# A change to a kernel

A Trainium2 kernel in Tile for eight cores. Each change is traced through the code before it is run; then its result is given, and at the end why.

## The inputs

From the reference program:

~~~python
D_MODEL = 1024
BATCH = 1
SEQ = 512
DEPTH = 2
N_META = 16
ATT_BLOCK = 128
ATT_HEADS = 16
ATT_HEAD_DIM = 64
DN_HEADS = 8
DN_HEAD_DIM = 128
DN_CONV = 4
DN_CHUNK = 64
FFN_DIM = 2816
FFN_CONV = 3
N_ATTN_LAYERS = (DEPTH + 1) // 2
N_DN_LAYERS = DEPTH // 2
ATT_HD = ATT_HEADS * ATT_HEAD_DIM
DN_HD = DN_HEADS * DN_HEAD_DIM
ATT_IN = 4 * ATT_HD + ATT_HEADS
DN_IN = 4 * DN_HD + 2 * DN_HEADS
EPS = 1e-6
NEG = -1e30
kernel_name = "fox_gdn_hybrid_trunk"
_drawn_inputs = setup_float32
def setup_float32(seed: int = 0) -> dict:
    key = jax.random.key(0)
    ks = jax.random.split(key, 24)
    D = D_MODEL
    nrm = lambda k, shape, s: jax.random.normal(k, shape, jnp.float32) * s
    gain = lambda k, shape: 1.0 + 0.1 * jax.random.normal(k, shape, jnp.float32)
    dt = jnp.exp(jax.random.uniform(ks[12], (N_DN_LAYERS, DN_HEADS), jnp.float32,
                                    np.log(1e-3), np.log(1e-1)))
    return {
        "x": nrm(ks[0], (BATCH, SEQ, D), 1.0),
        "meta_tokens": nrm(ks[1], (N_META, D), 1.0),
        "norm_mix_pre": gain(ks[2], (DEPTH, D)),
        "norm_mix_post": gain(ks[3], (DEPTH, D)),
        "norm_ffn_pre": gain(ks[4], (DEPTH, D)),
        "norm_ffn_post": gain(ks[5], (DEPTH, D)),
        "attn_w_in": nrm(ks[6], (N_ATTN_LAYERS, D, ATT_IN), D ** -0.5),
        "attn_b_forget": jax.random.uniform(ks[7], (N_ATTN_LAYERS, ATT_HEADS), jnp.float32, 2.0, 6.0),
        "attn_q_norm": gain(ks[8], (N_ATTN_LAYERS, ATT_HEAD_DIM)),
        "attn_k_norm": gain(ks[9], (N_ATTN_LAYERS, ATT_HEAD_DIM)),
        "attn_w_out": nrm(ks[10], (N_ATTN_LAYERS, ATT_HD, D), ATT_HD ** -0.5),
        "dn_w_in": nrm(ks[11], (N_DN_LAYERS, D, DN_IN), D ** -0.5),
        "dn_conv": nrm(ks[13], (N_DN_LAYERS, DN_CONV, 3 * DN_HD), DN_CONV ** -0.5),
        "dn_a_log": jnp.log(jax.random.uniform(ks[14], (N_DN_LAYERS, DN_HEADS), jnp.float32, 1.0, 16.0)),
        "dn_dt_bias": dt + jnp.log(-jnp.expm1(-dt)),
        "dn_o_norm": gain(ks[15], (N_DN_LAYERS, DN_HEAD_DIM)),
        "dn_w_out": nrm(ks[16], (N_DN_LAYERS, DN_HD, D), DN_HD ** -0.5),
        "ffn_w_up": nrm(ks[17], (DEPTH, D, 2 * FFN_DIM), D ** -0.5),
        "ffn_conv": nrm(ks[18], (DEPTH, FFN_CONV, 2 * FFN_DIM), FFN_CONV ** -0.5),
        "ffn_w_down": nrm(ks[19], (DEPTH, FFN_DIM, D), FFN_DIM ** -0.5),
    }
def setup_float32(seed=0):
    import zlib
    import numpy as np
    out = dict(_drawn_inputs(seed))
    spreads = {}
    factors = {}
    for name, (base, spread) in spreads.items():
        noise = np.random.default_rng([zlib.crc32(name.encode()), seed]).standard_normal(out[name].shape)
        drawn = base * np.exp(spread * noise) if base else spread * noise
        out[name] = __import__('jax').numpy.asarray(drawn.astype(out[name].dtype))
    for name, factor in factors.items():
        out[name] = (out[name] * factor).astype(out[name].dtype)
    return out
def setup_inputs():
    return {k: jnp.asarray(v).astype(jnp.bfloat16) for k, v in setup_float32(0).items()}
~~~

## The kernel

This version passes the check below. Parts that the changes do not touch are left out, as marked.

~~~python
import contextlib
from concourse import bass, mybir
F32 = mybir.dt.float32
I32 = mybir.dt.int32
BF = mybir.dt.bfloat16
AF = mybir.ActivationFunctionType
OP = mybir.AluOpType
AX = mybir.AxisListType
G = [list(range(8))]
EPS = 1e-6
NEG = -1e30
RK, RA, RB = 1.59495378e9, -2.25330471, 2.28251846
DBG = None
REC = None
MANUAL = ("PE", "Activation", "DVE")
NWARM = 84
ORDER = """
x0 wm x0 co p1 x1 qkB1 wm*2 x0 wm*2 ga vB wm*2 x1 x0 qkA0 x1*2 wm*2 x1 wm prA0f x0 co vA wm qkB0 p1 qkA1 qkA0 in
qkA1 wm x1 atB1 vA*2 wm atA0 vB p1 wm qkB0 x0 qkA1 vB qkA0 wm pvB qkA1*2 qkA0 atB0 p1 in vA pvA qkB1 qkB0 qkA0 qkA1
qkB0 vB qkB1*2 re in qkB0 wm qkB1 vA*2 prB1m vA*2 vB qkB0 atB1 atB0 prB0m vB vA*2 ga prA0m wm*2 atB0 vB atB1 atA1 wm
vA atB0 qkA0 atA1*3 prA1f atB1 wm atA0 vB atB0*2 wm vB*2 atA0 atB1*2 atA0 scA wm ga vB ga*2 wm atB1 atB0 atB1 atB0
wm ga*2 vB qkB1 wm ga chB atB1 ga atB1 atA0 atB1 atB0 atA0 atB0*2 atA1*2 wm*2 atA0 wm pa atA0 atB0 wm upB0 atA1 atB0
wm*2 atA0*2 atB0 upA0 atB0 atA1 atA0 atA1 atB1 atA0 atB1 atA1 atB0 atA1 atA0 atB0 atB1 atA0 atA1 pvA atA1 atB0 re
atB0 pa atA1 pvA*2 atB1*2 atB0*2 atB1 wm atB1*2 pvA*3 atB1 pa atB1 atB0 atB1 co atB0 pvA atB1 pvA atB0 dnB1 pa atB1
pvB pvA pvB*3 prA0m pvB prA0m pa prA0m*2 re fiB prA0m pvB*2 prA0m*2 pvB prA0m pa pvB*2 re prA0m*2 re prA0m pvB
poA0m*2 prB0m poA0m prB0m poA0m*2 scB poA0m prB0m dnB0 prB0m dnA0 prB0m*3 poA0m prB0m pa prB0m poA0m*2 prB0m poA0m
prB0m poB0m prB1f poB0m wm poA0m co wm poB0m poA0m wm pa wm poB0m poA0m wm*2 pa poB0m poA0m pa poA0m poB0m poA0m
poB0m*2 chA wm poA0m poB0m poA0m wm upA0 poB0m upA0 poB0m*4 wm upA0 poB0m*3 upA0*4 prA1m upA0*3 poB0m frB wm co upA0
upB0 upA0*2 upB0*2 upA0 upB0 pa dnA0 co dnA0*8 co upB0*3 prB0f dnA0 upB0 co dnA0 prA0f*4 upB0 poA0f upB0 poA0f frA
poA0f*6 upB0*2 wm poA0f wm upB0 poA0f upB0 poA0f*5 upB0 poA0f pa dnB0*6 poA0f*2 frA dnB0*2 wm*2 in frA*2 dnB0 deA*2
dnB0 frA*3 dnB0 prB0f deA prB0f cvA1 prB0f*2 poB0f cvA1 poB0f*2 cvA1 deA poB0f*2 cvA1 poB0f deA chA poB0f*2 deA chA
wm chA poB0f wm frA chA cvA0 poB0f*2 frA upB1 chA cvA2 poB0f cvA0 poB0f chA poB0f*3 frA cvA2 frA wm fiA chA poB0f wm
chA wm cvA0 wm poB0f chA*2 frB*2 cvA2 deA cvA0 frB*2 deB*2 chA*2 deB chA deB chA deB frB chA deB chA frB deB chA frB
deB chA cvB1 cvA2 vqA chA deB cvB1 vqA pa deA wm cvB1 vqA*3 cvB1 chA deB*3 chB vqA chB*2 chA chB frB chA pa chA deB
upA1 chB cvB0 chA chB vqA chA cvB0 vqA chA scA cvB0 chB scA*3 chB scA*2 wm scA*2 chB frB chB cvB0 cvB2 scA cvB2 wm
scA chB*2 scA*2 wm chB scA deB chB*5 wm prA1m cvB2 vqB chB prA1m cvB2 prA1m chB vqB prA1m vqB*2 chB prA1m vqB*2
prA1m chB prA1m dnA1 prA1m*2 vqB prA1m*2 poA1m chB*2 poA1m*2 vqB wm chB*2 poA1m*3 scB wm*2 scB poA1m wm scB*2 poA1m
scB*2 poA1m scB*6 frB poA1m wm*2 poA1m scB poA1m wm scB wm*4 poA1m scB prB1m*3 poA1m prB1m*3 poA1m prB1m*2 poA1m wm
prB1m poA1m prB1m poA1m prB1m poB1m upA1 poB1m*4 upA1 wm poB1m*4 wm upA1 poB1m*2 upA1 poB1m upA1 poB1m upA1 poB1m*2
upA1 poB1m upA1*2 poB1m*2 upB1 upA1*3 upB1 wm upA1 dnA1*5 upB1*8 dnA1 upB1*3 dnA1 upB1 dnA1 dnB1*4 dnA1 dnB1*2 dnA1
dnB1 dnA1 dnB1 prA1f*4 dnB1 wm x1 frB wm poA1f*2 wm poA1f*2 wm dnB1 poA1f dnB1 prB1f*2 poA1f*3 prB1f*2 poB1f poA1f
fiA poB1f*2 wm*2 fiA poB1f wm*6 poB1f*5 wm fiB*2
"""
def input_shard_spec():
    return {}
class Sched:
    def __init__(self, nc):
        self.nc = nc
        self.tasks, self.events, self.pe, self.dve, self.now = {}, {}, 0.0, 0.0, 0.0
        self.log, self.cur = [], None
    def spawn(self, name, gen, rank=5, t=None):
        assert name not in self.tasks, name
        self.tasks[name] = [self.now if t is None else t, (rank, len(self.tasks)), gen, None, self.cur]
    def set(self, name, after=0.0):
        self.events[name] = self.now + after
        if REC is not None:
            REC["ev"][name] = self.cur
    def step(self, name):
        task = self.tasks[name]
        if task[2] is None or (task[3] is not None and task[3] not in self.events):
            return False
        if task[3] is not None:
            task[0] = max(task[0], self.events[task[3]])
        start = max(task[0], self.pe)
        self.now = task[0]
        self.cur = (name, sum(k == name for k, _ in self.log))
        n0 = len(self.nc.cur_bb.bb.instructions) if REC is not None else 0
        try:
            y = next(task[2])
        except StopIteration:
            y = None
        if REC is not None:
            REC["steps"].append((self.cur, task[3], task[4], [i.name for i in list(self.nc.cur_bb.bb.instructions)[n0:]]))
        self.log.append((name, y))
        task[3] = None
        if y is None:
            task[2] = None
        elif isinstance(y, str) or isinstance(y[0], str):
            task[3] = y
        else:
            pe, lat, dve = y if len(y) == 3 else (*y, 0.0)
            t = task[0]
            if pe:
                self.pe = t = start + pe
            if dve:
                self.dve = max(t, self.dve) + dve
            task[0] = (max(t, self.dve) if dve and lat else t) + lat
        return True
    def run(self, order):
        late = []
        for name in order:
            late.append(name)
            again = True
            while again:
                again = False
                for name in late:
                    if name in self.tasks and self.step(name):
                        late.remove(name)
                        again = True
                        break
# ... lines 101 to 114 left out
def pec(n, cols):
    return n * max(cols, 64) / 2300
class Half:
    def __init__(self, s, c0, L, C, blocks, b0):
        self.s, self.c0, self.L, self.C = s, c0, L, C
        self.n = L // 8
        self.blocks = blocks
        self.b0 = b0
        self.nc = -(-L // C)
        self.ct = [min(C, L - i * C) for i in range(self.nc)]
    def __repr__(self):
        return self.s
HA = Half("A", 0, 256, 128, [128, 128], 0)
HB = Half("B", 256, 272, 96, [96, 96, 80], 2)
HS = [HA, HB]
BS = [0, 128, 256, 352, 448, 528]
def kernel(tc, ins, outs):
# ... lines 132 to 134 left out
    V, P = nc.vector, nc.gpsimd
# ... lines 136 to 138 left out
        def _run(f, *a, **k):
            i = f(*a, **k)
            A_.last = A_.last[-5:] + [i]
            return i
        @staticmethod
        def activation(*a, **k):
            return A_._run(nc.scalar.activation, *a, **k)
        @staticmethod
        def copy(*a, **k):
            return A_._run(nc.scalar.copy, *a, **k)
        @staticmethod
        def mul(*a, **k):
            return A_._run(nc.scalar.mul, *a, **k)
    def dump(name, ap):
        if DBG is None:
            return
        d = nc.dram_tensor("dbg_" + name, list(ap.shape), ap.dtype)
        nc.sync.dma_start(out=d[:], in_=ap)
        DBG[name] = "dbg_" + name
    paced = []
    SYNC = mybir.DependencyInfo(mybir.DependencyClass.Sync, mybir.DependencyReason.DATA)
    held, hold = [], []
    def sync(out, in_):
        if hold:
            held.append(lambda: nc.sync.dma_start(out=out, in_=in_))
            return None
        return nc.sync.dma_start(out=out, in_=in_)
    def load(out, in_, depth=2):
        if hold:
            held.append(lambda: load(out, in_, depth))
            return None
        d = nc.sync.dma_start(out=out, in_=in_)
        if len(paced) >= depth:
            tc.add_manual_dep(d.ins, paced[-depth].ins.name, SYNC, reason="pace")
        paced.append(d)
        return d
    NOSYNC = mybir.DependencyInfo(mybir.DependencyClass.NoSync, mybir.DependencyReason.DATA)
    epoch = {"load": None, "users": []}
    SETS = {AF.Ln: ("natural_log_exp_and_others",), AF.Tanh: ("exp_and_others", "gelu_apprx_tanh_and_others"),
            AF.Exp: ("natural_log_exp_and_others", "exp_and_others"), AF.Gelu_apprx_tanh: ("gelu_apprx_tanh_and_others",)}
    def table(name):
        if epoch.get("name") == name:
            return
        i = nc.scalar.preload_act_table_set(name)
        for u in epoch["users"] + A_.last + ([epoch["load"]] if epoch["load"] is not None else []):
            tc.add_manual_dep(i.ins, u.ins.name, NOSYNC, reason="table")
        epoch["load"], epoch["users"], epoch["name"] = i, [], name
    def act(out, in_, func, **k):
        if epoch.get("name") not in SETS[func]:
            table(SETS[func][0])
        i = nc.scalar.activation(out, in_, func, **k)
        tc.add_manual_dep(i.ins, epoch["load"].ins.name, NOSYNC, reason="table")
        epoch["users"].append(i)
        return i
    with (
# ... lines 194 to 198 left out
    ):
        ep_c = tc.sbuf_pool(name="ep", bufs=1)
        ep = ep_c.__enter__()
        def ps(shape=None, dt=F32):
            return pp.tile(shape or [128, 512], dt, name="ps", tag="ps", bufs=8)
        def mm(o, l, r, s=True, e=True):
            return nc.tensor.matmul(o, l, r, start=s, stop=e)
        def tmp(shape, dt, name, tag=None, bufs=2):
            early = name[:2] in ("xn", "rq", "lf", "ch", "nc", "PT", "os", "mx", "mn") or name in ("sq", "rc")
            return (ep if early else sp).tile(shape, dt, name=name, tag=tag or name, bufs=bufs)
        x = ins["x"][0]
        meta = ins["meta_tokens"]
        xr = ep.tile([64, 1024], BF, name="xr")
        mt = ep.tile([16, 1024], BF, name="mt")
        w0 = wp.tile([128, 8, 516], BF, name="w0")
        win = ins["attn_w_in"][0].rearrange("(k p) c -> p k c", p=128)
        ident = cp.tile([128, 128], BF, name="ident")
        V.memset(ident[:], 1.0)
        P.affine_select(out=ident[:], in_=ident[:], pattern=[[-1, 128]], compare_op=OP.is_equal, fill=0.0, base=0, channel_multiplier=1)
        prm1 = cp.tile([16, 128], BF, name="prm1")
        prmq = cp.tile([2, 128], BF, name="prmq")
        prm2 = cp.tile([49, 128], BF, name="prm2")
        bfr = cp.tile([1, 2], BF, name="bfr")
        bf2 = cp.tile([1, 2], BF, name="bf2")
        fcr = cp.tile([12, 352], BF, name="fcr")
        dcr = cp.tile([4, 3, 128], BF, name="dcr")
# ... lines 225 to 229 left out
        for s in range(4):
            if s == 2:
                hold.append(1)
            load(w0[:, :, s * 128:(s + 1) * 128], win[:, :, bass.ds(pid * 128 + 1024 * s, 128)], 4)
            if s == 1:
                for j, n in enumerate(["attn_q_norm", "attn_k_norm"]):
                    nc.sync.dma_start(out=prmq[j:j + 1, :].rearrange("o (h d) -> o h d", h=2),
                                        in_=ins[n][0:1, :].unsqueeze(1).to_broadcast([1, 2, 64]))
                nc.sync.dma_start(out=bfr[:, 0:2], in_=ins["attn_b_forget"][0:1, bass.ds(pid * 2, 2)])
                nc.sync.dma_start(out=w0[:, :, 512:514], in_=win[:, :, bass.ds(pid * 2 + 4096, 2)])
        def load_params():
            for j, n in enumerate(["norm_mix_post", "norm_ffn_pre", "norm_ffn_post"]):
                sync(out=prm2[j * 16:j * 16 + 16, :], in_=ins[n].rearrange("l (k p) -> (l k) p", p=128))
            sync(out=prm2[48:49, :], in_=ins["dn_o_norm"][0:1, :])
            sync(out=bf2[:, 0:1], in_=ins["dn_a_log"][0:1, bass.ds(pid, 1)])
            sync(out=bf2[:, 1:2], in_=ins["dn_dt_bias"][0:1, bass.ds(pid, 1)])
            for l in range(2):
                for gu in range(2):
                    r = (l * 2 + gu) * 3
                    sync(out=fcr[r:r + 3, :], in_=ins["ffn_conv"][l][:, bass.ds(pid * 352 + gu * 2816, 352)])
            sync(out=dcr[:], in_=ins["dn_conv"][0].rearrange("t (s c) -> t s c", s=3)[:, :, bass.ds(pid * 128, 128)])
        def load_wo(l, src):
            t = wp.tile([128, 8, 1024], BF, name=f"wo{l}", tag="wo")
            src = src.rearrange("(k p) n -> p k n", p=128)
            for k in range(8):
                load(t[:, k], src[:, k])
            return t
        load_params()
        cat = nc.dram_tensor("cat", [128, 1024], BF)
        sync(out=cat[0:16, :], in_=meta[:, :])
        sync(out=cat[16:128, :].rearrange("(r a) c -> r a c", a=16), in_=x[0:224, :].rearrange("(r b a) c -> r b a c", b=2, a=16)[:, 1])
        xo = [ep.tile([H.n, 1024], BF, name=f"xo{H.s}") for H in HS]
# ... lines 262 to 265 left out
        def load_up(l):
            t = wp.tile([128, 8, 704], BF, name=f"up{l}")
            src = ins["ffn_w_up"][l].rearrange("(k p) c -> p k c", p=128)
            for k in range(0, 8, 2):
                for gu in range(2):
                    load(t[:, k:k + 2, gu * 352:gu * 352 + 352], src[:, k:k + 2, bass.ds(pid * 352 + gu * 2816, 352)])
            return t
        def load_down(l):
            t = wp.tile([128, 3, 1024], BF, name=f"down{l}")
            for m in range(3):
                n = 128 if m < 2 else 96
                load(t[0:n, m], ins["ffn_w_down"][l][bass.ds(pid * 352 + m * 128, n), :])
            return t
        up0 = load_up(0)
        dw0 = load_down(0)
        w1 = wp.tile([128, 8, 512], BF, name="w1")
        win1 = ins["dn_w_in"][0].rearrange("(k p) c -> p k c", p=128)
        wba = wp.tile([128, 8, 2], BF, name="wba")
# ... lines 284 to 290 left out
        blk64 = cp.tile([128, 128], BF, name="blk64")
        V.memset(blk64[:], 0.0)
        V.memset(blk64[0:64, 0:64], 1.0 / 64)
        V.memset(blk64[64:128, 64:128], 1.0 / 64)
        warm = cp.tile([128, 512], BF, name="warm")
        V.memset(warm[:], 0.0)
        onesD = cp.tile([128, 128], BF, name="onesD")
        V.memset(onesD[:], 1.0 / 1024)
        onerow = cp.tile([1, 128], BF, name="onerow")
        V.memset(onerow[:], 1.0)
        epsrow = cp.tile([1, 64], BF, name="epsrow")
        V.memset(epsrow[:], EPS)
        epsc = cp.tile([128, 2], F32, name="epsc")
        V.memset(epsc[:, 0:1], EPS)
        V.memset(epsc[:, 1:2], 1.0)
        eps = epsc[:, 0:1]
        one = epsc[:, 1:2]
        maskU = cp.tile([128, 128], BF, name="maskU")
        triw = cp.tile([128, 272], BF, name="triw")
        mall = cp.tile([34, 1], F32, name="mall")
        V.memset(maskU[:], 0.0)
        V.memset(triw[:], 1.0)
        V.memset(mall[:], 0.0)
        pc = cp.tile([128, 128], F32, name="pc")
        scb = cp.tile([128, 4], F32, name="scb")
        gq8 = cp.tile([128, 1], F32, name="gq8")
        gok = cp.tile([128, 1], F32, name="gok")
        ealog = cp.tile([128, 1], F32, name="ealog")
        fcc = cp.tile([128, 3, 12], F32, name="fcc")
        dcc = cp.tile([128, 12], F32, name="dcc")
        dgs = cp.tile([128, 12, 128], BF, name="dgs")
        def params1():
            t = ps([128, 64], BF)
            nc.tensor.transpose(t[:, 0:16], prm1[:], ident[0:16, 0:16])
            V.tensor_copy(pc[:, 0:16], t[:, 0:16])
            ev("pc")
            yield 0.1, 0
            t = ps([128, 64], BF)
            nc.tensor.transpose(t[:, 0:2], prmq[:], ident[0:2, 0:2])
            V.tensor_copy(pc[:, 65:67], t[:, 0:2])
            V.tensor_scalar(gq8[:], pc[:, 65:66], 0.125, None, OP.mult)
            ev("pq")
            yield 0.1, 0
            t = ps()
            mm(t[:, 0:2], onerow[:], bfr[:])
            V.tensor_copy(scb[:, 0:2], t[:, 0:2])
            ev("pb")
            yield 0.1, 0
        def params2():
            t = ps([128, 64], BF)
            nc.tensor.transpose(t[:, 0:49], prm2[:], ident[0:49, 0:49])
            V.tensor_copy(pc[:, 16:65], t[:, 0:49])
            V.tensor_scalar(gok[:], pc[:, 64:65], 0.5, None, OP.mult)
            t = ps()
            mm(t[:, 0:2], onerow[:], bf2[:])
            V.tensor_copy(scb[:, 2:4], t[:, 0:2])
            act(ealog[:], scb[:, 2:3], AF.Exp)
            t = ps([128, 3, 12], BF)
            for m in range(3):
                M = 128 if m < 2 else 96
                nc.tensor.transpose(t[0:M, m], fcr[:, m * 128:m * 128 + M], ident[0:12, 0:12])
            V.tensor_copy(fcc[:, 0:2], t[:, 0:2])
            V.tensor_copy(fcc[0:96, 2], t[0:96, 2])
            t = ps([128, 3, 4], BF)
            for s in range(3):
                nc.tensor.transpose(t[:, s], dcr[:, s], ident[0:4, 0:4])
            V.tensor_copy(dcc[:], t[:].rearrange("p s t -> p (s t)"))
        def rsqrt(dst, src, shape, nm):
            y = tmp(shape, F32, "rsy" + nm)
            q = tmp(shape, F32, "rsq" + nm)
            V.tensor_scalar(y[:].bitcast(I32), src.bitcast(I32), -0.5, RK, OP.mult, OP.add)
            yield 0, 0.12, 0.1
            V.tensor_tensor(q[:], y[:], y[:], OP.mult)
            yield 0, 0.12, 0.1
            V.tensor_tensor(q[:], q[:], src, OP.mult)
            yield 0, 0.12, 0.1
            h2 = tmp(shape, F32, "rsh" + nm)
            V.scalar_tensor_tensor(h2[:], q[:], RA, q[:], OP.add, OP.mult)
            yield 0, 0.12, 0.1
            V.scalar_tensor_tensor(dst, h2[:], RB, y[:], OP.add, OP.mult)
            yield 0, 0.12, 0.1
        wos, ups, dws = (wo0, wo1), (up0, up1), (dw0, dw1)
        aT = ep.tile([128, 8, 528], BF, name="aT")
        ms = ep.tile([128, 6], F32, name="ms")
        def gains(w):
            return pc[:, 0:8].unsqueeze(2).to_broadcast([128, 8, w])
        def t_x(i):
            n = 64 if i else 16
            src = xr if i else mt
            m = ms[0:n, 3 * i:3 * i + 1]
            m2 = ms[0:n, 3 * i + 1:3 * i + 3]
            sq = ep.tile([n, 1024], BF, name=f"xn{i}")
            A_.activation(sq[:, 0:512], src[:, 0:512], AF.Square, scale=1.0 / 32, accum_out=m2[:, 0:1])
            V.scalar_tensor_tensor(sq[:, 512:], src[:, 512:], 1.0 / 1024, src[:, 512:], OP.mult, OP.mult, accum_out=m2[:, 1:2])
            yield 0, 0
            V.tensor_tensor(m, m2[:, 0:1], m2[:, 1:2], OP.add)
            act(m, m, AF.Ln, bias=eps[0:n])
            act(m, m, AF.Exp, scale=-0.5)
            yield 0, 0
            d = ep.tile([n, n], BF, name=f"dg{i}")
            V.tensor_scalar(d[:], ident[0:n, 0:n], m, None, OP.mult)
            yield 0, 0
            t = ps([128, 8, 64])
            for k in range(8):
                mm(t[:, k, 0:n], src[:, k * 128:(k + 1) * 128], d[:])
            yield "pc"
            if i == 0:
                V.tensor_tensor(aT[:, :, 0:16], t[:, :, 0:16], gains(16), OP.mult)
                ev("meta")
                yield 0.1, 0
                return
            parts = []
            for H, c, w in ((HA, 0, 30), (HB, 30, 34)):
                a = ep.tile([128, 8, w], BF, name="xt" + H.s)
                made = V.tensor_tensor(a[:], t[:, :, c:c + w], gains(w), OP.mult)
                parts.append((H, a, w))
            yield 0.1, 0
            hold.clear()
            last = None
            for f in held:
                d = f()
                if last is None:
                    tc.add_manual_dep(d.ins, made.ins.name, SYNC, reason="pace")
                else:
                    tc.add_manual_dep(d.ins, last.ins.name, NOSYNC, reason="pace")
                last = d
            ev("ld")
            pairs = []
            for H, a, w in parts:
                c = 16 if H is HA else H.c0
                pairs.append((a[:], aT[:, :, c:c + 8 * w].rearrange("p k (r t) -> p k r t", t=w)))
            exchange(*pairs, repeat="R p k f -> S p k R f")
            ev(("x", HA))
            ev(("x", HB))
            yield 0, 0
        def t_warm():
            for _ in range(NWARM):
                mm(ps()[:], ident[:], warm[:])
                yield 0.26, 2.5
        qa = ep.tile([128, 2, 528], BF, name="qa")
        ka = ep.tile([128, 2, 528], BF, name="ka")
        P.memset(ka[96:128], 1.0)
        va = ep.tile([128, 5, 2, 65], BF, name="va")
        gate = ep.tile([128, 5, 128], BF, name="gate")
        zf = ep.tile([128, 5, 2], F32, name="zf")
        lfx = ep.tile([128, 5, 2, 34], BF, name="lfx")
        car = ep.tile([34, 1], F32, name="car")
        ogs = [ep.tile([128, 128], BF, name=f"og{b}") for b in range(5)]
        sch = Sched(nc)
        ev = sch.set
        def t_init():
            V.memset(qa[64:128], 1.0)
            yield 0, 0
            V.memset(ka[64:96], 0.0)
            yield 0, 0
            V.memset(va[:, :, :, 64:65], 2.0)
            V.memset(zf[:], 0.0)
            V.memset(lfx[:], 0.0)
            ev("init")
            yield 0, 0
        def t_qk(H, s):
            cs = slice(H.c0, H.c0 + H.L)
            yield "meta"
            yield ("x", H)
            p = ps()
            for k in range(8):
                mm(p[:, 0:H.L], w0[:, k, s * 128:(s + 1) * 128], aT[:, k, cs], k == 0, k == 7)
            sq = tmp([128, 272], BF, "sq")
            A_.activation(sq[:, 0:H.L], p[:, 0:H.L], AF.Square)
            yield pec(8, H.L), 0.45
            yield "pq"
            p2 = ps()
            mm(p2[:, 0:H.L], blk64[:], sq[:, 0:H.L])
            r = tmp([128, 272], F32, "rqk")
            act(r[:, 0:H.L], p2[:, 0:H.L], AF.Ln, bias=eps)
            act(r[:, 0:H.L], r[:, 0:H.L], AF.Exp, scale=-0.5)
            gc = gq8[:] if s == 0 else pc[:, 66:67]
            dst = qa if s == 0 else ka
            for hh in range(2):
                sl = slice(64 * hh, 64 * hh + 64)
                V.scalar_tensor_tensor(dst[0:64, hh, cs], p[sl, 0:H.L], gc[sl], r[sl, 0:H.L], OP.mult, OP.mult)
            yield pec(1, H.L), 2.0
            ev(("qk", H, s))
        def t_v(H):
            yield "meta"
            yield ("x", H)
            yield "ld"
            yield "pb"
            for j, nb in enumerate(H.blocks):
                b = H.b0 + j
                p = ps()
                for k in range(8):
                    mm(p[0:nb, 0:258], aT[:, k, BS[b]:BS[b] + nb], w0[:, k, 256:514], k == 0, k == 7)
                V.tensor_tensor(zf[0:nb, b], p[0:nb, 256:258], scb[0:nb, 0:2], OP.add)
                V.tensor_copy(va[0:nb, b, :, 0:64], p[0:nb, 0:128].rearrange("p (h d) -> p h d", h=2))
                A_.copy(ogs[b][0:nb], p[0:nb, 128:256])
                yield pec(8, 258), 0
            yield 0, 0.5
            bs = slice(H.b0, H.b0 + len(H.blocks))
            nb = len(H.blocks)
            lf = tmp([128, 3, 2], F32, "lf")
            A_.activation(lf[:, 0:nb], zf[:, bs], AF.Abs)
            act(lf[:, 0:nb], lf[:, 0:nb], AF.Exp, scale=-1.0)
            act(lf[:, 0:nb], lf[:, 0:nb], AF.Ln, bias=one)
            ev(("ln", H))
            V.scalar_tensor_tensor(lf[:, 0:nb], zf[:, bs], 0.0, lf[:, 0:nb], OP.min, OP.subtract)
            hi = tmp([128, 3, 2], BF, "lfh")
            V.tensor_copy(hi[:, 0:nb], lf[:, 0:nb])
            for d in range(2):
                V.tensor_copy(lfx[:, bs, 0, d:d + 33:32], lf[:, 0:nb])
            for d in range(2):
                V.tensor_tensor(lfx[:, bs, 1, d:d + 33:32], lf[:, 0:nb], hi[:, 0:nb], OP.subtract)
            yield 0, 2.2
            yield "c0"
            p = ps()
            for j, kb in enumerate(H.blocks):
                for e in range(2):
                    c = BS[H.b0 + j] - H.c0
                    mm(p[0:34, c:H.L], lfx[0:kb, H.b0 + j, e, :], triw[0:kb, 0:H.L - c], j == 0 and e == 0, j == nb - 1 and e == 1)
            c = p[0:34, 0:H.L]
            chi = tmp([34, 272], BF, "chi", bufs=1)
            ncf = tmp([34, 272], F32, "ncf", bufs=1)
            if H is HA:
                A_.activation(chi[:, 0:H.L], c, AF.Copy, scale=-1.0)
                V.tensor_scalar(ncf[:, 0:H.L], c, -1.0, None, OP.mult)
                V.tensor_copy(car[:], p[0:34, H.L - 1:H.L])
            else:
                V.tensor_scalar(ncf[:, 0:H.L], c, car[:], -1.0, OP.add, OP.mult)
                A_.copy(chi[:, 0:H.L], ncf[:, 0:H.L])
            for hh in range(2):
                r = slice(32 * hh, 32 * hh + 2)
                V.scalar_tensor_tensor(ka[64:66, hh, H.c0:H.c0 + H.L], chi[r, 0:H.L], mall[r], ncf[r, 0:H.L], OP.mult, OP.add)
            yield pec(4, 200), 1.6
            ev(("c", H))
        def t_gates():
            yield ("ln", HA)
            yield ("ln", HB)
            table("exp_and_others")
            for b in range(5):
                nb = BS[b + 1] - BS[b]
                act(gate[0:nb, b], ogs[b][0:nb], AF.Tanh, scale=0.5)
                V.tensor_scalar(gate[0:nb, b], gate[0:nb, b], 1.0, None, OP.add)
                yield 0, 0
            yield 0, 0
            ev("exp")
        def t_res():
            yield "ld"
            yield 0, 0
            for H, t in zip(HS, xo):
                p = ps([128, 8, 34], BF)
                for k in range(8):
                    nc.tensor.transpose(p[:, k, 0:H.n], t[:, k * 128:(k + 1) * 128], ident[0:H.n, 0:H.n])
                h = ap.tile([128, 8, H.n], F32, name=f"h0{H.s}", tag="h" + H.s, bufs=2)
                V.tensor_copy(h[:], p[:, :, 0:H.n])
                H.h = h
                yield pec(8, 64), 0
            ev("res")
        def t_params():
            yield "ld"
            yield 0, 0
            params2()
            yield 0.4, 0
            ev("params")
            yield from make_fdg(0)
            ev(("fdg", 0))
            for j in range(12):
                P.tensor_scalar(dgs[:, j], ident[:], dcc[:, j:j + 1], None, OP.mult)
                if j % 2:
                    yield 0, 0
            ev("dgs")
            yield from make_fdg(1)
            ev(("fdg", 1))
        def t_att(H, hh):
            c0, L, nb = H.c0, H.L, len(H.blocks)
            tg = f"{H.s}{hh}"
            mns = []
            mxps = []
            if H is HB:
                yield ("qk", HA, 1)
                yield ("qk", HB, 0)
                yield ("c", HA)
                for j, nq in enumerate(H.blocks):
                    b = H.b0 + j
                    mxp = tmp([128, 2], F32, "mxp" + tg, bufs=3)
                    s0 = ps()
                    mm(s0[0:nq, 0:256], qa[0:66, hh, BS[b]:BS[b] + nq], ka[0:66, hh, 0:256])
                    V.tensor_reduce(mxp[0:nq, 0:1], s0[0:nq, 0:256], AX.X, OP.max)
                    mxps.append(mxp)
                    yield pec(1, 256), 0, 0.35
            yield ("qk", H, 0)
            yield ("qk", H, 1)
            yield ("c", H)
            yield "exp"
            yield "c0"
            for j, nq in enumerate(H.blocks):
                b = H.b0 + j
                ql = qa[0:66, hh, BS[b]:BS[b] + nq]
                s1 = ps()
                d0 = BS[b] - c0
                if d0:
                    mm(s1[0:nq, 0:d0], ql, ka[0:66, hh, c0:c0 + d0])
                dg = s1[0:nq, d0:d0 + nq]
                mm(dg, ql, ka[0:66, hh, BS[b]:BS[b] + nq], True, False)
                mm(dg, ident[0:nq, 0:nq], maskU[0:nq, 0:nq], False, True)
                mn = tmp([128, 1], BF, "mn" + tg, bufs=3)
# ... lines 596 to 599 left out
                else:
                    V.tensor_reduce(mn[0:nq], s1[0:nq, 0:d0 + nq], AX.X, OP.max, negate=True)
                mns.append((mn, d0, nq))
                yield pec(2, d0 + nq), 0, 0.35
            yield 0, 0.3, 0.01
            pr = ps()
            for mn, d0, nq in mns:
                mm(pr[96:97, d0:d0 + nq], mn[0:nq], ident[0:nq, 0:nq])
            A_.copy(qa[96:97, hh, c0:c0 + L], pr[96:97, 0:L])
            yield pec(3, 64) + 0.1, 0.5
            if hh == 0:
                H.pt = ep.tile([128, 2 * (H.b0 + nb), 272], BF, name="pt" + H.s, tag="pt" + H.s)
# ... lines 612 to 615 left out
            for b in range(H.b0 + nb):
                kb = BS[b + 1] - BS[b]
                q0 = max(BS[b], c0)
                N = c0 + L - q0
                s2 = ps()
                kl = ka[0:97, hh, BS[b]:BS[b] + kb]
                if b >= H.b0:
                    mm(s2[0:kb, 0:kb], kl, qa[0:97, hh, q0:q0 + kb], True, False)
# ... lines 624 to 634 left out
        def t_pv(H):
# ... lines 636 to 639 left out
            ob = ap.tile([128, 8, H.n], BF, name="ob" + H.s, tag="ob" + H.s)
            obf = ob[:].rearrange("p r t -> p (r t)")
            osbs = []
            for j, nq in enumerate(H.blocks):
# ... lines 644 to 646 left out
                for hh in range(2):
                    for kbi in range(b + 1):
                        kb = BS[kbi + 1] - BS[kbi]
                        pt, q0 = H.PT[hh, kbi]
                        mm(po[0:nq, hh], pt[0:kb, BS[b] - q0:BS[b] - q0 + nq], va[0:kb, kbi, hh, :], kbi == 0, kbi == b)
                rc = tmp([128, 2], F32, "rc", bufs=4)
                V.reciprocal(rc[0:nq], po[0:nq, :, 64])
                for hh in range(2):
                    V.scalar_tensor_tensor(osb[0:nq, hh * 64:hh * 64 + 64], po[0:nq, hh, 0:64], rc[0:nq, hh:hh + 1], gate[0:nq, b, hh * 64:hh * 64 + 64], OP.mult, OP.mult)
                osbs.append((osb, b, nq))
                yield pec(2 * (b + 1), 64), 0
            yield 0, 0.6
            for osb, b, nq in osbs:
                t = ps([128, 128], BF)
                nc.tensor.transpose(t[:, 0:nq], osb[0:nq, :], ident[0:nq, 0:nq])
                A_.copy(obf[:, BS[b] - H.c0:BS[b] - H.c0 + nq], t[:, 0:nq])
                yield 0.05, 0
            yield 0, 0.4
            if H is HA:
                dump("obA", ob[:])
            send_heads(H, ob, 0)
            yield 0, 1.7
            ev(("oT", H, 0))
        turn = []
        def exchange(*pairs, **pat):
            turn.append(0)
            with tc.collective(replica_groups=G, shared_outs=[d for _, d in pairs], sems=len(pairs), stream=len(turn) % 2) as cc:
                incs = [cc.remote_dma_broadcast_einops(d, s, remote_sem=r, **pat) for (s, d), r in zip(pairs, cc.sems)]
                for (_, d), r, inc in zip(pairs, cc.sems, incs):
                    cc.wait_inc(r, inc, acquire=[d])
        def send_heads(H, ob, l):
            H.oT = ap.tile([128, 8, H.n], BF, name="oT" + H.s, tag="oT" + H.s)
            exchange((ob[:], H.oT[:]), rearrange="R p S f -> S p R f")
        def gather(H, an):
            g = ap.tile([128, 8, 8, H.n], BF, name="g" + H.s, tag="g" + H.s)
            exchange((an[:], g[:]), repeat="R p k f -> S p k R f")
            H.g = g[:].rearrange("p k r f -> p k (r f)")
# ... lines 684 to 686 left out
            def gcol(base):
                return pc[:, base:base + 8].unsqueeze(2).to_broadcast([128, 8, n])
# ... lines 689 to 703 left out
        def t_post(H, l, ffn, f, gpost, gpre, gcol):
            n = H.n
            def stat(src):
                sq = tmp([128, 8, n], BF, "sqn" + H.s)
                A_.activation(sq[:], src, AF.Square)
                return sq
            def stat2(sq):
                p = ps()
                mm(p[:, 0:n], onerow[:], epsrow[:, 0:n], True, False)
                for k in range(8):
                    mm(p[:, 0:n], onesD[:], sq[:, k, :], False, k == 7)
                r = tmp([128, n], BF, "rst" + H.s)
                yield pec(9, n), 0.1
                yield from rsqrt(r[:], p[:, 0:n], [128, n], H.s)
                return r[:].unsqueeze(1).to_broadcast([128, 8, n])
# ... lines 719 to 724 left out
            if gpre is None:
                hb = ap.tile([128, 8, n], BF, name="hb" + H.s)
# ... lines 727 to 732 left out
            hn = ap.tile([128, 8, n], F32, name="hn", tag="h" + H.s, bufs=2)
# ... lines 734 to 740 left out
            an = ap.tile([128, 8, n], BF, name="an", tag="an" + H.s)
# ... lines 742 to 747 left out
        for H in HS:
            gbs[H] = ap.tile([128, 3, H.L], BF, name="gb" + H.s)
        ucs = [ap.tile([128, 530], BF, name=f"uc{i}") for i in range(6)]
        for u in ucs:
            V.memset(u[:, 0:2], 0.0)
        PEC = [(2, 0), (2, 1)]
        fdg = cp.tile([128, 2, 4, 3, 128], BF, name="fdg")
        def make_fdg(l):
            for i, (m, gu) in enumerate(PEC):
                M = 128 if m < 2 else 96
                for tp in range(3):
                    c = (l * 2 + gu) * 3 + tp
                    V.tensor_scalar(fdg[0:M, l, i, tp, 0:M], ident[0:M, 0:M], fcc[0:M, m, c:c + 1], None, OP.mult)
                yield 0, 0
        def t_up(H, l):
            n, L, c0 = H.n, H.L, H.c0
            gb = gbs[H]
            yield ("g", H, l, False)
# ... lines 766 to 773 left out
            def conv(m, gu):
                M = 128 if m < 2 else 96
                u = ucs[m * 2 + gu]
                p = ps()
                for tp in range(3):
                    mm(p[0:M, 0:L], fdg[0:M, l, PEC.index((m, gu)), tp, 0:M], u[0:M, tp + c0:tp + c0 + L], tp == 0, tp == 2)
                if gu == 0:
                    gl = tmp([128, 272], BF, "gl" + H.s)
                    act(gl[0:M, 0:L], p[0:M, 0:L], AF.Gelu_apprx_tanh)
                    res[m, 0] = gl[0:M, 0:L]
                else:
                    res[m, 1] = p[0:M, 0:L]
            def prod(m):
                M = 128 if m < 2 else 96
                V.tensor_tensor(gb[0:M, m, :], res[m, 0], res[m, 1], OP.mult)
            for m in range(3):
                M = 128 if m < 2 else 96
                for gu in range(2):
# ... lines 792 to 795 left out
                    u = ucs[m * 2 + gu]
                    A_.copy(u[0:M, 2 + c0:2 + c0 + L], p[0:M, 0:L])
                    yield pec(8, L), 0
                    if (m, gu) in PEC:
# ... lines 800 to 804 left out
                    elif gu == 0:
# ... lines 806 to 808 left out
                        for tp in (1, 0):
                            V.scalar_tensor_tensor(y[0:M, 0:L], u[0:M, tp + c0:tp + c0 + L], cw[:, tp:tp + 1], y[0:M, 0:L], OP.mult, OP.add)
                        res[m, 0] = y[0:M, 0:L]
                    else:
# ... lines 813 to 816 left out
                        for tp, d in ((1, y), (0, yb)):
                            V.scalar_tensor_tensor(d[0:M, 0:L], u[0:M, tp + c0:tp + c0 + L], cw[:, tp:tp + 1], y[0:M, 0:L], OP.mult, OP.add)
                        res[m, 1] = yb[0:M, 0:L]
                    if gu == 1:
# ... lines 821 to 833 left out
        def t_down(H, l):
# ... lines 835 to 837 left out
            part = ap.tile([128, 8, 8, n], BF, name="ps" + H.s, tag="ps" + H.s)
            for m in range(8):
                p = ps()
                for kt in range(3):
                    K = 128 if kt < 2 else 96
# ... lines 843 to 846 left out
            recv = ap.tile([128, 8, 8 * n], BF, name="pr" + H.s, tag="pr" + H.s)
# ... lines 848 to 851 left out
        trs = cp.tile([128, 128], BF, name="trs")
        ones1 = cp.tile([128, 128], BF, name="ones1")
        maskA = cp.tile([128, 128], BF, name="maskA")
        bands = {b: cp.tile([128, 128], BF, name=f"band{b}") for b in (16, 32, 64)}
        offs = {b: cp.tile([128, 128], BF, name=f"off{b}") for b in (16, 32, 64)}
        tri = triw
        ntri = cp.tile([128, 128], BF, name="ntri")
        def t_const():
# ... lines 860 to 863 left out
            yield 0, 0
            ev("c0")
            yield "exp"
            V.memset(ones1[:], 1.0)
# ... lines 868 to 884 left out
        def t_front(H):
            yield ("g", H, 0, True)
            if H is HA:
# ... lines 888 to 891 left out
                pools["ncs"] = [gp.tile([128, 531], BF, name=f"nc{s}") for s in range(3)]
                for u in pools["ncs"]:
                    P.memset(u[:, 0:3], 0.0)
            else:
                yield ("fr", HA)
                yield ("tanh", HA)
            gp = pools["gp"]
            L, C, n = H.L, H.C, H.nc
            T = n * C
# ... lines 901 to 910 left out
            for s in (1, 0, 2):
                p = ps()
                for k in range(8):
                    mm(p[:, 0:L], w1[:, k, s * 128:(s + 1) * 128], g[:, k, :], k == 0, k == 7)
                (V.tensor_copy if s == 1 else A_.copy)(pools["ncs"][s][:, 3 + H.c0:3 + H.c0 + L], p[:, 0:L])
                yield pec(8, L), 0, 0.35 if s == 1 else 0
                sch.spawn(f"cv{H.s}{s}", t_conv(H, s), 3, sch.pe + 0.45)
# ... lines 918 to 926 left out
            H.sog = gp.tile([128, T], BF, name="sog" + H.s)
# ... lines 928 to 932 left out
        def t_conv(H, s):
            gp = pools["gp"]
            L, T = H.L, H.nc * H.C
            u = pools["ncs"][s]
            p2 = ps()
            for tp in range(4):
                mm(p2[:, 0:L], dgs[:, 4 * s + tp], u[:, tp + H.c0:tp + H.c0 + L], tp == 0, tp == 3)
            yield pec(4, L), 0
            yield ("lnd", H)
            th = tmp([128, 272], BF, "th")
            act(th[:, 0:L], p2[:, 0:L], AF.Tanh, scale=0.5)
            a = gp.tile([128, T], BF, name=f"act{s}" + H.s)
# ... lines 945 to 953 left out
        def t_dec(H, pb):
            gp = pools["gp"]
            L, C, n = H.L, H.C, H.nc
            T = n * C
            def new(nm, shape, dt=BF):
                return gp.tile(shape, dt, name=nm + H.s)
# ... lines 960 to 970 left out
            act(za[:], za[:], AF.Exp, scale=-1.0)
            if H is HA:
                act(za[:], za[:], AF.Ln, bias=one[0:C])
            H.beta = new("beta", [C, n], F32)
# ... lines 975 to 1046 left out
        def t_chunk(H):
# ... lines 1048 to 1051 left out
            T = n * C
            tg = H.s
            def new(nm, shape, dt=BF, tag=None, bufs=1):
                return gp.tile(shape, dt, name=nm + tg, tag=(tag or nm) + tg, bufs=bufs)
            def bc(m):
                return m[0:C, 0:C].unsqueeze(1).to_broadcast([C, n, C])
# ... lines 1058 to 1077 left out
            A = new("Am", [C, n, C])
# ... lines 1079 to 1095 left out
            def bmm(l, r, add=None):
                p = ps()
                for b in range(n):
                    d = p[0:C, b * C:(b + 1) * C]
                    if add is not None:
                        mm(d, ident[0:C, 0:C], add[:, b], True, False)
                    mm(d, l[:, b], r[:, b], add is None, True)
                return p[0:C, 0:T]
            def flat(t):
                return t[:].rearrange("p b c -> p (b c)")
# ... lines 1106 to 1130 left out
            def cb(m):
                return m.unsqueeze(2).to_broadcast([C, n, 128])
# ... lines 1133 to 1137 left out
            for b in (16, 32, 64):
                R = new(f"R{b}", [C, n, C], tag="r", bufs=2)
# ... lines 1140 to 1147 left out
                X = Xn
# ... lines 1149 to 1151 left out
            W = new("W", [C, n, 128])
# ... lines 1153 to 1175 left out
        def t_vq(H, vb, vrow):
            gp = pools["gp"]
            C, n = H.C, H.nc
            T = n * C
# ... lines 1180 to 1193 left out
            H.QT = gp.tile([C, n, C], BF, name="QT" + tg)
            V.tensor_tensor(H.QT[:].rearrange("p b c -> p (b c)"), pk[0:C, 0:T], H.dT[:].rearrange("p b c -> p (b c)"), OP.mult)
            H.qd = gp.tile([128, T], BF, name="qd" + tg)
# ... lines 1197 to 1205 left out
            H.qe = gp.tile([C, n], F32, name="qe" + tg)
# ... lines 1207 to 1209 left out
        def t_scan(H):
            yield ("chunk", H)
            if H is HB:
                yield ("state", HA)
            gp = pools["gp"]
            C, n = H.C, H.nc
            tg = H.s
            S = pools.get("S")
            ob = ap.tile([128, 8, H.n], BF, name="ob1" + tg, tag="ob" + tg)
            obf = ob[:].rearrange("p r t -> p (r t)")
            var = gp.tile([C, n], F32, name="var" + tg)
            po = ps()
            for b in range(n):
                sl = slice(b * C, (b + 1) * C)
                S0 = S
                if not (H is HB and b == n - 1):
# ... lines 1226 to 1229 left out
                    S = gp.tile([128, 128], BF, name=f"S{tg}{b}")
# ... lines 1231 to 1243 left out
            ro = gp.tile([C, n], F32, name="ro" + tg)
            yield from rsqrt(ro[:], var[:], [C, n], "o" + tg)
            orow = gp.tile([C, n, 128], BF, name="orow" + tg)
# ... lines 1247 to 1256 left out
        def t_final(H):
            yield ("out", H)
            if H is HA:
                pools["c"].__exit__(None, None, None)
                pools["c"] = tc.sbuf_pool(name="op", bufs=1)
# ... lines 1262 to 1264 left out
            yt = [op.tile([n, 512], BF, name=f"yt{H.s}{j}") for j in range(2)]
            ya = [op.tile([n, 8, 512], BF, name=f"ya{H.s}{j}") for j in range(2)]
# ... lines 1267 to 1272 left out
            exchange(*[(a[:], b[:]) for a, b in zip(yt, ya)], repeat="R p f -> S p R f")
            if H is HA:
                pools["ya"] = ya
                return
            for j, a in enumerate(pools["ya"]):
                o = out[0][:, j * 512:(j + 1) * 512]
                nc.scalar.dma_start(out=o[0:16, :], in_=a[16:32, 0])
                nc.sync.dma_start(out=o[16:240].rearrange("(r p) f -> p r f", p=HA.n), in_=a[:, 1:8])
            for j, a in enumerate(ya):
                nc.sync.dma_start(
                    out=out[0][240:512, j * 512:(j + 1) * 512].rearrange("(r p) f -> p r f", p=n), in_=a[:])
        for i in (1, 0):
            sch.spawn(f"x{i}", t_x(i), 0)
        for H in HS:
            for s in range(2):
                sch.spawn(f"qk{H.s}{s}", t_qk(H, s))
        for H in HS:
            sch.spawn("v" + H.s, t_v(H))
        sch.spawn("ga", t_gates())
        sch.spawn("in", t_init(), 0)
        sch.spawn("wm", t_warm(), 9)
        sch.spawn("p1", params1(), 0)
        sch.spawn("re", t_res())
        sch.spawn("pa", t_params())
        sch.spawn("co", t_const(), 8)
        for H in HS:
            for hh in range(2):
                sch.spawn(f"at{H.s}{hh}", t_att(H, hh), 4)
            sch.spawn("pv" + H.s, t_pv(H), 3)
        for l in range(2):
            if l == 1:
                for H in HS:
                    sch.spawn("fr" + H.s, t_front(H), 5)
                    sch.spawn("ch" + H.s, t_chunk(H), 3)
                    sch.spawn("sc" + H.s, t_scan(H), 1)
            for H in HS:
                sch.spawn(f"pr{H.s}{l}m", t_proj(H, l, False), 0)
                sch.spawn(f"up{H.s}{l}", t_up(H, l), 6)
                sch.spawn(f"dn{H.s}{l}", t_down(H, l), 5.5)
                sch.spawn(f"pr{H.s}{l}f", t_proj(H, l, True), 5)
        for H in HS:
            sch.spawn("fi" + H.s, t_final(H), 0)
        with contextlib.ExitStack() as es:
# ... lines 1316 to 1320 left out
~~~

## The check

Each version is built for the chip and then run in the instruction-level simulator with its race detector on. The run must end, and the outputs must be finite and agree with the reference within bounds. A version can fail by a data race, a semaphore race, a deadlock, NaN or inf, wrong values, a read of memory that it has not written, or a refusal by the build. The simulator fills memory that was never written with NaN and refuses most reads of bytes that still belong to an earlier tile. Tile gives a tile its slot at its first write; tiles of one tag take their slots in the order in which the code first writes them, while other ready work may be reordered; a deadlock over slots is found when the kernel is built.

## Change 1, to the kernel above

~~~diff
--- before.py
+++ after.py
@@ -13,9 +13,9 @@
 DBG = None
 REC = None
 MANUAL = ("PE", "Activation", "DVE")
-NWARM = 84
+NWARM = 92
 ORDER = """
-x0 wm x0 co p1 x1 qkB1 wm*2 x0 wm*2 ga vB wm*2 x1 x0 qkA0 x1*2 wm*2 x1 wm prA0f x0 co vA wm qkB0 p1 qkA1 qkA0 in
+x0 wm x0 co p1 x1 qkB1 wm*2 x0 wm*2 ga vB wm*2 x1 x0 qkA0 x1*2 wm*2 x1 wm prA0f x0 co vA wm qkB0 p1 qkA1 qkA0 in*2
 qkA1 wm x1 atB1 vA*2 wm atA0 vB p1 wm qkB0 x0 qkA1 vB qkA0 wm pvB qkA1*2 qkA0 atB0 p1 in vA pvA qkB1 qkB0 qkA0 qkA1
 qkB0 vB qkB1*2 re in qkB0 wm qkB1 vA*2 prB1m vA*2 vB qkB0 atB1 atB0 prB0m vB vA*2 ga prA0m wm*2 atB0 vB atB1 atA1 wm
 vA atB0 qkA0 atA1*3 prA1f atB1 wm atA0 vB atB0*2 wm vB*2 atA0 atB1*2 atA0 scA wm ga vB ga*2 wm atB1 atB0 atB1 atB0
@@ -370,7 +370,7 @@
             V.scalar_tensor_tensor(dst, h2[:], RB, y[:], OP.add, OP.mult)
             yield 0, 0.12, 0.1
         wos, ups, dws = (wo0, wo1), (up0, up1), (dw0, dw1)
-        aT = ep.tile([128, 8, 528], BF, name="aT")
+        aT = {H: ep.tile([128, 8, H.L], BF, name="aT" + H.s) for H in HS}
         ms = ep.tile([128, 6], F32, name="ms")
         def gains(w):
             return pc[:, 0:8].unsqueeze(2).to_broadcast([128, 8, w])
@@ -395,7 +395,7 @@
                 mm(t[:, k, 0:n], src[:, k * 128:(k + 1) * 128], d[:])
             yield "pc"
             if i == 0:
-                V.tensor_tensor(aT[:, :, 0:16], t[:, :, 0:16], gains(16), OP.mult)
+                V.tensor_tensor(aT[HA][:, :, 0:16], t[:, :, 0:16], gains(16), OP.mult)
                 ev("meta")
                 yield 0.1, 0
                 return
@@ -417,8 +417,8 @@
             ev("ld")
             pairs = []
             for H, a, w in parts:
-                c = 16 if H is HA else H.c0
-                pairs.append((a[:], aT[:, :, c:c + 8 * w].rearrange("p k (r t) -> p k r t", t=w)))
+                c = 16 if H is HA else 0
+                pairs.append((a[:], aT[H][:, :, c:c + 8 * w].rearrange("p k (r t) -> p k r t", t=w)))
             exchange(*pairs, repeat="R p k f -> S p k R f")
             ev(("x", HA))
             ev(("x", HB))
@@ -429,7 +429,6 @@
                 yield 0.26, 2.5
         qa = ep.tile([128, 2, 528], BF, name="qa")
         ka = ep.tile([128, 2, 528], BF, name="ka")
-        P.memset(ka[96:128], 1.0)
         va = ep.tile([128, 5, 2, 65], BF, name="va")
         gate = ep.tile([128, 5, 128], BF, name="gate")
         zf = ep.tile([128, 5, 2], F32, name="zf")
@@ -443,6 +442,8 @@
             yield 0, 0
             V.memset(ka[64:96], 0.0)
             yield 0, 0
+            V.memset(ka[96:128], 1.0)
+            yield 0, 0
             V.memset(va[:, :, :, 64:65], 2.0)
             V.memset(zf[:], 0.0)
             V.memset(lfx[:], 0.0)
@@ -454,7 +455,7 @@
             yield ("x", H)
             p = ps()
             for k in range(8):
-                mm(p[:, 0:H.L], w0[:, k, s * 128:(s + 1) * 128], aT[:, k, cs], k == 0, k == 7)
+                mm(p[:, 0:H.L], w0[:, k, s * 128:(s + 1) * 128], aT[H][:, k, :], k == 0, k == 7)
             sq = tmp([128, 272], BF, "sq")
             A_.activation(sq[:, 0:H.L], p[:, 0:H.L], AF.Square)
             yield pec(8, H.L), 0.45
@@ -480,7 +481,7 @@
                 b = H.b0 + j
                 p = ps()
                 for k in range(8):
-                    mm(p[0:nb, 0:258], aT[:, k, BS[b]:BS[b] + nb], w0[:, k, 256:514], k == 0, k == 7)
+                    mm(p[0:nb, 0:258], aT[H][:, k, BS[b] - H.c0:BS[b] - H.c0 + nb], w0[:, k, 256:514], k == 0, k == 7)
                 V.tensor_tensor(zf[0:nb, b], p[0:nb, 256:258], scb[0:nb, 0:2], OP.add)
                 V.tensor_copy(va[0:nb, b, :, 0:64], p[0:nb, 0:128].rearrange("p (h d) -> p h d", h=2))
                 A_.copy(ogs[b][0:nb], p[0:nb, 128:256])
~~~

### Trace

1. The diff, hunk by hunk.
   - `NWARM` goes from 84 to 92. In `ORDER`, the `in` that ends the first line becomes `in*2`.
   - The tile `aT` [128, 8, 528] becomes two tiles, `aTA` [128, 8, 256] and `aTB` [128, 8, 272], held in a dict keyed by half, in pool `ep`.
   - `t_x(0)` writes the meta columns 0:16 into `aT[HA]`.
   - `t_x(1)` builds its exchange destinations per half, with offset 16 for A and 0 for B.
   - `P.memset(ka[96:128], 1.0)` leaves the setup code. `V.memset(ka[96:128], 1.0)` enters `t_init` with its own yield.
   - `t_qk` reads `aT[H][:, k, :]`. `t_v` reads `aT[H]` at `BS[b] - H.c0`.

2. Space and tags. The old tile takes 8·528·2 = 8448 B per partition. The new ones take 8·256·2 = 4096 and 8·272·2 = 4352, which sum to 8448, and both are multiples of 32. Could the two share a slot in a pool with `bufs=1`? Their names differ, `aTA` against `aTB`. `xo` is built in the same pattern with `name=f"xo{H.s}"`; neither passes a tag, so distinct names give distinct slots. `Half` defines only `__repr__`, so it hashes by identity, as `gbs[H]` needs too.

3. Coverage of `aT[HA]`. Meta writes 0:16. The exchange destination is `aT[H][:, :, c:c + 8 * w]` with c = 16, w = 30, so 16:256. Together they cover 0:256 = HA.L. For HB, c = 0 and w = 34, so 0:272 = HB.L. The rearranges give [128, 8, 8, 30] and [128, 8, 8, 34], the same shapes as before, with only the k stride changed (256 or 272 in place of 528). No column stays unwritten.

4. Readers of `aT`. `t_qk` streams 256 or 272 columns into `p[:, 0:H.L]`, which match and stay under 512 fp32. In `t_v`, HA has b = 0 with 0:128 and b = 1 with 128:256. HB has b = 2 with 0:96, b = 3 with 96:192 and b = 4 with 448 − 256 = 192 to 272 (80 rows). The last slice ends exactly at the tile edge. `cs` stays defined and still indexes `dst[0:64, hh, cs]` in `qa` and `ka`, which keep 528 columns.

5. Ordering of the remote writes. Is a reader of `aT[HB]` still ordered behind the arrivals? `exchange` passes `shared_outs=[d for _, d in pairs]`, `sems=len(pairs)` = 2, and per pair `cc.wait_inc(r, inc, acquire=[d])`. Each destination has its own semaphore and its own acquire, and each is now its own tile. `t_qk` and `t_v` yield on both `"meta"` and `("x", H)`, so their matmuls are written after the exchange and after the meta write. Each half reads one tile, whose acquire covers it. A tile whose first write is the exchange is already the case for `g` and `oT`, so `aTB` brings no new situation. The local write to 0:16 and the remote write to 16:256 touch disjoint columns of `aTA`, as they did in the one tile.

6. The steps of `t_init`. Formerly there were three yields plus the ending step: four, and `ORDER` holds `in` four times (end of line 1; `p1 in vA`; `re in qkB0`; `wm*2 in frA*2`). Now there are four yields plus the end: five, and `in*2` makes five. The task waits on no event, so its occurrences are not held by an event. Occurrences 1 and 2 give `qa` and `ka[64:96]`; occurrence 3 (second line) gives `ka[96:128]`; occurrence 4 (third line) gives `va`, `zf`, `lfx` and `ev("init")`, in the place those had before. The memsets of `zf` and `lfx` therefore do not move against the writes of `t_v`.

7. Is row 96 of `ka` written before it is read? Its reader is `kl = ka[0:97, hh, ...]` in `t_att`, reached only after `yield ("c", H)` and `yield "exp"`. `"exp"` comes from `t_gates`, which needs `("ln", HA)` and `("ln", HB)`. In `t_v(HB)`, four steps yield event names, three run the blocks and one yields `0, 0.5`, so `ln` falls in the ninth step. The `vB` occurrences reach seven only by the end of the third line, so the ninth is later than that, and the memset on the second line precedes it. The earlier reads `ka[0:66]` do not touch row 96.

8. Other writes to `ka`. Rows 64:66 get the values formed from `chi` and `ncf` in `t_v` after `ln`. `V.memset(ka[64:96], 0.0)` is now earlier, not later, so it cannot erase them. The new memset covers rows 96:128 alone, so it overlaps neither rows 0:64 from `t_qk` nor rows 64:66.

9. Legality of the moved memset. VectorE writes SBUF at start partition 96 over 32 partitions, with no input. The Trainium skill's hazard of two SBUF inputs in different quadrants needs two inputs, and this has none. The engine changes from GpSimd to VectorE, and Tile derives the semaphores to the matmuls from the tile accesses. The removed GpSimd memset carried no manual dependency and no event. Its neighbour there, the `affine_select` on `ident`, does not use `ka`.

10. `NWARM` = 92. Does `ORDER` supply the steps? Counting `wm` with multiplicities line by line gives 85, which is 84 yields plus the end. Now 93 steps exist, so after the listed order the generator has eight yields left, plus its end. The printed `run` loop only steps named tasks; what follows it (lines 101 to 114) is left out, so whether leftovers are drained, ignored or asserted on cannot be seen. If they are drained, the extras are `mm(ps()[:], ident[:], warm[:])`: each writes a fresh `ps` slot that nothing reads, with `start` and `stop` true and both operands constant tiles. They add only writes that rotate the eight slots. If they are ignored, they are simply never written. `t_warm` opens no pool and sets no event, so no other task waits on it.

11. The PSUM order in the listed part. The first 84 `wm` steps land where they did. The 85th occurrence, before `fiB*2`, now emits a matmul instead of ending the generator. One more `ps` tile rotates there, ahead of the final step's tiles. Tile orders the slot reuse behind the release of earlier users, and a warm tile has no reader to hold it.

12. Weighing. The split of `aT` keeps every index inside its tile and all columns written. The riskiest new access is the read of `ka[0:97]` after the moved memset, closed by `yield "exp"` against the second-line `in`. What stays open is the unseen tail of `run` with an unfinished `wm`, and no printed line makes that fail. The forecast is a pass.

Verdict before the run: it passes the check (chance of passing: 84 in 100).

### Result

The version passed the check.

## Why change 1 passed

A near version read memory that it had not written, or went out of bounds:

~~~text
concourse.bass_interp.WorkerFailure: Worker process crashed during simulation: 1 (exit code 1), 2 (exit code 1), 3 (exit code 1), 5 (exit code 1), 6 (exit code 1), 7 (exit code 1), 8 (exit code 1)
Worker 1 raised RuntimeError: Attempt to read data for sbuf tensor lfx_185 (id: 52) accessed memory that's partially uninitialized
(The other workers' errors are in this exception's `raised`, and on stderr.)
~~~

From that version to this one:

~~~diff
--- before.py
+++ after.py
@@ -16,5 +16,5 @@
 NWARM = 92
 ORDER = """
-x0 wm x0 co p1 x1 qkB1 wm*2 x0 wm*2 ga vB wm*2 x1 x0 qkA0 x1*2 wm*2 x1 wm prA0f x0 co vA wm qkB0 p1 qkA1 qkA0 in
+x0 wm x0 co p1 x1 qkB1 wm*2 x0 wm*2 ga vB wm*2 x1 x0 qkA0 x1*2 wm*2 x1 wm prA0f x0 co vA wm qkB0 p1 qkA1 qkA0 in*2
 qkA1 wm x1 atB1 vA*2 wm atA0 vB p1 wm qkB0 x0 qkA1 vB qkA0 wm pvB qkA1*2 qkA0 atB0 p1 in vA pvA qkB1 qkB0 qkA0 qkA1
 qkB0 vB qkB1*2 re in qkB0 wm qkB1 vA*2 prB1m vA*2 vB qkB0 atB1 atB0 prB0m vB vA*2 ga prA0m wm*2 atB0 vB atB1 atA1 wm
~~~

The place most likely to break is the body of `t_init` that is now its fourth. Each `ORDER` token steps its task once. With the `ka[96:128]` memset added, `t_init` has four yields plus its end, so `va[..., 64:65]`, `zf` and `lfx` are filled in step 4. `in*2` puts step 4 at `re in qkB0`, where step 3 ran before. At that point `vB` has had four tokens and `vA` four, all of them event yields, so no block of `t_v` has yet written `zf` or `va`, and no matmul has read `lfx`.

The near version differs only in that token. Its four `in` tokens leave `re in` to do the `ka` memset and push step 4 to `wm*2 in frA*2`. By then `t_v` has written only columns 0, 1, 32 and 33 of `lfx`, and its matmul takes all 34 columns of `lfx[0:kb, H.b0 + j, e, :]` as an operand. That matches "partially uninitialized" for `lfx_185`; the message does not name the reading instruction, but that matmul is the only reader of `lfx` in the printed code.

The rule comes from the code (one token, one step) and the message. Column 64 of `va`, from which the matmul in `t_pv` forms the divisor, would also have been read unset there; not run. The split of `aT` holds: 0:16 plus 16:256, and 0:272.

On a chip. No chip run of this version is shown, and a pass in the simulator leaves that open.

The trace in hindsight. The forecast was right. Step 6 decided it: five `t_init` steps against five `in` tokens, with step 4 landing at the third-line `in`. The near version's run confirms that this count is what matters.

Step 10 is false in one number: "the generator has eight yields left, plus its end". `ORDER` holds 85 `wm` tokens and 92 yields exist, so seven yields remain, plus the end: eight steps. The 85 itself recounts correctly. Step 2 is loose in one clause: `Half` defines `__init__` as well as `__repr__`, which leaves its hashing by identity as stated.

The treatment of leftover `wm` steps rested on left-out lines after `run`; the pass settles that they do no harm. Steps 3, 4 and 7 recount as written. The pass also agrees with step 5 on the separate acquires for the two `aT` tiles.

To carry over. When a yield is added to a generator driven by a hand-written order string, count its steps against its tokens, and find where each later body now lands relative to the first readers of what it fills.
